# A change to a kernel

A Trainium2 kernel in raw Bass. Each change is traced through the code before it is run; then its result is given, and at the end why.

## The inputs

From the reference program:

~~~python
D_MODEL = 1024
BATCH = 1
SEQ = 2048
DEPTH = 1
CHUNK = 64
Q_BLOCK = 128
ATT_HEADS = 4
ATT_HEAD_DIM = 64
ATT_V_DIM = 2 * ATT_HEAD_DIM
ATT_QK_WIDTH = 2 * ATT_HEADS * ATT_HEAD_DIM
ATT_WIDTH = ATT_HEADS * ATT_V_DIM
CONV_WIDTH = D_MODEL // 2
CONV_K = 3
ROPE_THETA = 500000.0
ROPE_DIM = ATT_HEAD_DIM // 4
NORM_EPS = 1e-6
SUBLN_EPS = 1e-5
N_BRANCH = 2
SPLIT_SIZES = (ATT_QK_WIDTH, ATT_QK_WIDTH, ATT_WIDTH, ATT_WIDTH,
               CONV_WIDTH, CONV_WIDTH, CONV_WIDTH, CONV_WIDTH,
               D_MODEL, D_MODEL)
IN_WIDTH = sum(SPLIT_SIZES)
kernel_name = "hybrid_diffattn_shortconv_gated_block"
_drawn_inputs = setup_inputs
def setup_inputs(seed: int = 0) -> dict:
    key = jax.random.key(seed)
    ks = jax.random.split(key, 16)
    f32 = jnp.float32
    x = jax.random.normal(ks[0], (BATCH, SEQ, D_MODEL), f32)
    positions = jnp.broadcast_to(jnp.arange(SEQ, dtype=jnp.int32)[None, :], (BATCH, SEQ))
    pre_norm_w = 1.0 + 0.02 * jax.random.normal(ks[1], (DEPTH, D_MODEL), f32)
    w_in = jax.random.normal(ks[2], (DEPTH, D_MODEL, IN_WIDTH), f32) * D_MODEL ** -0.5
    merge_bias = 0.01 * jax.random.normal(ks[3], (DEPTH, N_BRANCH, D_MODEL), f32)
    lambda_q1 = 0.1 * jax.random.normal(ks[4], (DEPTH, ATT_HEAD_DIM), f32)
    lambda_k1 = 0.1 * jax.random.normal(ks[5], (DEPTH, ATT_HEAD_DIM), f32)
    lambda_q2 = 0.1 * jax.random.normal(ks[6], (DEPTH, ATT_HEAD_DIM), f32)
    lambda_k2 = 0.1 * jax.random.normal(ks[7], (DEPTH, ATT_HEAD_DIM), f32)
    subln_w = 1.0 + 0.02 * jax.random.normal(ks[8], (DEPTH, ATT_V_DIM), f32)
    w_att_out = jax.random.normal(ks[9], (DEPTH, ATT_WIDTH, D_MODEL), f32) * ATT_WIDTH ** -0.5
    conv_w = jax.random.normal(ks[10], (DEPTH, CONV_K, 1, CONV_WIDTH), f32) * CONV_K ** -0.5
    w_conv_out = jax.random.normal(ks[11], (DEPTH, CONV_WIDTH, D_MODEL), f32) * CONV_WIDTH ** -0.5
    w_out = jax.random.normal(ks[12], (DEPTH, D_MODEL, D_MODEL), f32) * D_MODEL ** -0.5
    post_norm_w = 1.0 + 0.02 * jax.random.normal(ks[13], (DEPTH, D_MODEL), f32)
    return {"x": x, "positions": positions, "pre_norm_w": pre_norm_w, "w_in": w_in,
            "merge_bias": merge_bias, "lambda_q1": lambda_q1, "lambda_k1": lambda_k1,
            "lambda_q2": lambda_q2, "lambda_k2": lambda_k2, "subln_w": subln_w,
            "w_att_out": w_att_out, "conv_w": conv_w, "w_conv_out": w_conv_out,
            "w_out": w_out, "post_norm_w": post_norm_w}
def setup_inputs(seed=0):
    import zlib
    import numpy as np
    out = dict(_drawn_inputs(seed))
    spreads = {}
    factors = {'merge_bias': 8.0,
     'lambda_k1': 3.875,
     'lambda_q2': 4.14,
     'subln_w': 5.938,
     'post_norm_w': 3.885}
    for name, (base, spread) in spreads.items():
        noise = np.random.default_rng([zlib.crc32(name.encode()), seed]).standard_normal(out[name].shape)
        drawn = base * np.exp(spread * noise) if base else spread * noise
        out[name] = __import__('jax').numpy.asarray(drawn.astype(out[name].dtype))
    for name, factor in factors.items():
        out[name] = (out[name] * factor).astype(out[name].dtype)
    return out
~~~

## The kernel

This version passes the check below. Parts that the changes do not touch are left out, as marked.

~~~python
from contextlib import ExitStack
import numpy as np
import concourse.bass as bass
import concourse.mybir as mybir
from concourse.alu_op_type import AluOpType as ALU
ACT = mybir.ActivationFunctionType
F32 = mybir.dt.float32
F32R = mybir.dt.float32r
I32 = mybir.dt.int32
AX_X = mybir.AxisListType.X
P = 128
D = 1024
S = 2048
KT = D // P
CHUNK_SHIFT = 6
VH = 4
SH = 2 * VH
HD = 64
VD = 128
WIDTH = 512
ROPE = HD // 4
HALF = ROPE // 2
# ... lines 23 to 30 left out
BLK = 512
NB = S // BLK
NT = S // P
QPB = BLK // P
QK_TILES = 8
Z_TILES = 4
CONV_TILES = 16
GATE_TILES = 16
# ... lines 39 to 42 left out
LINE = QK_TILES + Z_TILES + CONV_TILES
CONV_P = Z_TILES
QK_P = CONV_P + CONV_TILES
PIECES = GATE_TILES + KT
QK_ORDER = (0, 4, 1, 5, 2, 6, 3, 7)
SEQ = [(p, b) for p in range(LINE - 2) for b in range(NB)] + [
    (p, b) for b in (1, 2, 3, 0) for p in (LINE - 2, LINE - 1)]
AT = {pb: i for i, pb in enumerate(SEQ)}
# ... lines 51 to 55 left out
TILES = VH * NT
PAIRS = TILES // 2
QB = 2 * P
UNITS = GATE_TILES * NB
PER_UNIT = 3 * KT
# ... lines 61 to 66 stand in the diff
def kind_of(p):
    return "z" if p < CONV_P else "conv" if p < QK_P else "qk"
def place_of(p):
    return p if p < CONV_P else (p - CONV_P) % 4 if p < QK_P else tile_of(p) % 4
def stores_of(p):
    if kind_of(p) == "conv":
        return 1 if place_of(p) == 3 else 0
    if kind_of(p) == "qk":
        return 4 if place_of(p) == 0 else len(segments(place_of(p)))
    return 1
def segments(j):
    at, out = (j - 1) * P, []
    while at < j * P:
        to = min(j * P, (at // REST + 1) * REST)
        out.append((at - (j - 1) * P, to - (j - 1) * P, at // REST * HD + ROPE + at % REST))
        at = to
# ... lines 83 to 88 stand in the diff
    return (i % 4, i // 4 + 1) if i < 8 else (i % 2, 3 + (i - 8) // 2)
def x_user_before(i):
    return None if i < 4 else i - 4 if i < 10 else i - 2
class Plan:
# ... lines 93 to 112 left out
    def tile(self, G):
        pair, i = divmod(G, NT)
# ... lines 115 to 121 left out
        return not self.causal or c == self.chunks(G)[-1][0]
    def before(self, G):
# ... lines 124 to 129 stand in the diff
        return self.uses(G, c) and (G % NT == 0 or not self.uses(G - 1, c))
    def last_use(self, G, c):
        return self.uses(G, c) and (G % NT == NT - 1 or not self.uses(G + 1, c))
# ... lines 133 to 164 left out
def build(nc, t):
    with ExitStack() as whole:
        def sem(name):
            return whole.enter_context(nc.semaphore(name))
        def held(name, shape, dt=F32, ctx=whole):
            return ctx.enter_context(nc.sbuf_tensor(name, shape, dt))
        def scratch(name, shape):
            return nc.dram_tensor(name, shape, F32, kind="Internal").ap()
        bank = [whole.enter_context(nc.psum_tensor(f"bank{i}", [P, 512], F32)) for i in range(8)]
        qk_s = scratch("qk_s", [2, 2, WIDTH, S])
        v_s = scratch("v_s", [2, S, WIDTH])
        z_s = scratch("z_s", [WIDTH, S])
        cv_s = scratch("cv_s", [2, WIDTH, S])
        gate_s = scratch("gate_s", [2 * D, S])
# ... lines 179 to 182 left out
        split_s = scratch("split_s", [PIECES, P, 2, D])
# ... lines 184 to 194 left out
        room = ExitStack()
# ... lines 196 to 209 left out
        stage = [held(f"stage{i}", [P, 2, BLK], F32, kept) for i in range(4)]
# ... lines 211 to 229 left out
        tmp = [held(f"tmp{i}", [P, BLK], F32, kept) for i in range(3)]
# ... lines 231 to 234 left out
        held("cu_place", [P, S + 8], F32, kept)
        cos_t = held("cos_t", [P, S], F32, kept)
        sin_t = held("sin_t", [P, S], F32, kept)
# ... lines 238 to 249 stand in the diff
        mx = held("mx", [P, 2, NB], F32, room)
        m2 = held("m2", [P, 2], F32, room)
        nbias = [held(f"nbias{b}", [P, 2], F32, room) for b in range(2)]
# ... lines 253 to 274 left out
        wa, br, wo_hi, wo_lo, wo_raw, ring = [None] * KT, [None] * KT, [None] * KT, [None] * KT, [None] * KT, [None] * RING
# ... lines 276 to 307 left out
        post_w = held("post_w", [P, D], F32, late)
# ... lines 309 to 319 left out
        consts_ready = sem("consts_ready")
# ... lines 321 to 337 left out
        hi_done, sig_done = sem("hi_done"), sem("sig_done")
# ... lines 339 to 342 left out
        stored = [sem(f"stored{i}") for i in range(4)]
        kc_in, fills_ready = sem("kc_in"), sem("fills_ready")
        k_loaded = [sem(f"k_loaded{i}") for i in range(NB)]
        v_loaded = [sem(f"v_loaded{i}") for i in range(NB)]
        q_loaded = [sem(f"q_loaded{i}") for i in range(2)]
        z_loaded = [sem(f"z_loaded{i}") for i in range(2)]
        qk_done, scored, reduced, nb_ready = sem("qk_done"), sem("scored"), sem("reduced"), sem("nb_ready")
# ... lines 350 to 353 left out
        pv_done, sq_done, ss_done, ln_done, r_done = (
            sem("pv_done"), sem("sq_done"), sem("ss_done"), sem("ln_done"), sem("r_done"))
        o_normed, o_gated, o_hi_done, o_lo_done = (
            sem("o_normed"), sem("o_gated"), sem("o_hi_done"), sem("o_lo_done"))
        att_stored = [sem(f"att_stored{i}") for i in range(2)]
        unit_w = [sem(f"unit_w{i}") for i in range(2)]
        ht_in = [sem(f"ht_in{i}") for i in range(KT // 2)]
        ht_free, unit_done, gate_out = sem("ht_free"), sem("unit_done"), sem("gate_out")
        gate_stored = [sem(f"gate_stored{i}") for i in range(2)]
        wa_in = [sem(f"wa_in{i}") for i in range(4)]
        wo_in = [sem(f"wo_in{i}") for i in range(KT // 2)]
        wo_hi_done, wo_lo_done = sem("wo_hi_done"), sem("wo_lo_done")
        br_in = [sem(f"br_in{half}") for half in range(2)]
        post_in = sem("post_in")
        ring_loaded = [sem(f"ring_loaded{i}") for i in range(RING)]
        gate_ready = sem("gate_ready")
        y_done, y_gated, m_sum, m_hi_done, m_lo_done = (
            sem("y_done"), sem("y_gated"), sem("m_sum"), sem("m_hi_done"), sem("m_lo_done"))
        f_done, f_sq, f_sum, f_root, f_recip, f_scaled, f_out = (
            sem("f_done"), sem("f_sq"), sem("f_sum"), sem("f_root"), sem("f_recip"),
            sem("f_scaled"), sem("f_out"))
        y_stored = [sem(f"y_stored{i}") for i in range(RING)]
# ... lines 376 to 395 left out
        def ring_at(n, i):
            return (n * USES + i) % RING
        def ring_count(n, i):
            return (n * USES + i) // RING + 1
        def rows_before(n, i):
            return sum(x % USES >= 2 * KT for x in range((n * USES + i) % RING, n * USES + i, RING))
        @block.sync
        def _(sp):
            def load_x(i):
                before = x_user_before(i)
                if before is not None:
                    sp.wait_ge(x_normed, before + 1)
                sp.dma_start(x_in[x_place(i)[0]][:], t["x"][i * P:(i + 1) * P, :]).then_inc(x_loaded[x_place(i)[0]], 16)
            load_x(0)
# ... lines 410 to 417 stand in the diff
                    sp.wait_ge(w_lo_done, p + 3)
                    sp.wait_ge(w_hi_done, p + 3)
# ... lines 420 to 459 left out
            def before_tile(p):
# ... lines 461 to 470 left out
                if p == QK_P:
                    for s_ in piece_stored:
                        sp.wait_ge(s_, 16 * PIECES // 2)
                    sp.dma_start(cos_t[:], rope_s[0]).then_inc(table_in, 16)
# ... lines 475 to 500 stand in the diff
                if qa is not None:
                    store_piece(qa)
                    load_piece(qb)
                for b in range(NB):
                    store_block(p, b)
                if qb is not None:
# ... lines 507 to 522 stand in the diff
                for half in range(2):
                    for at in (0, HD):
                        sp.dma_start(q_st[B % 2][at:at + HD, half].bitcast(F32),
                                     qk_s[0, half, pair * P:(pair + 1) * P, qs].rearrange("(h j) n -> j h n", h=2)
                                     ).then_inc(q_loaded[B % 2], 16)
            def load_unit(u):
                if u >= 4:
                    sp.wait_ge(unit_done, u - 1)
                sp.dma_start(unit_weights(u)[:].bitcast(F32),
                             split_s[u % GATE_TILES].rearrange("p s (k c) -> p s k c", k=KT)).then_inc(unit_w[u % 2], 16)
            for p in (LINE - 2, LINE - 1):
                before_tile(p)
            for i, (p, b) in enumerate(SEQ[-2 * NB:]):
                store_block(p, b)
                if i == 1:
                    sp.wait_ge(proj_done, AT[LINE - 1, 1] + 1)
                    for s_ in stored:
                        sp.wait_ge(s_, 16 * stores_before(FIRST_PAIR_P))
                    sp.wait_ge(ht_stored, 16 * (NB - 1))
# ... lines 542 to 565 stand in the diff
                sp.dma_start(gate_s[g * P:(g + 1) * P, bb * BLK:(bb + 1) * BLK], gate_st[u % 2][:]
                             ).then_inc(gate_stored[u % 2], 16)
            def load_h(bb, k):
                sp.dma_start(h_slot(bb, k).bitcast(F32), ht_s[bb - 1][:, k]).then_inc(ht_in[k // 2], 16)
            def store_att(plan, B):
                pair, ti = plan.tile(2 * B)
                sp.wait_ge(o_lo_done, B + 1)
                sp.dma_start(att_s[:, pair * VD:(pair + 1) * VD, ti // 2 * QB:ti // 2 * QB + QB]
                             .rearrange("s p e -> p s e"), o_st[B % 2][:]).then_inc(att_stored[B % 2], 16)
            def load_branch(n, k):
                b = NB - 1 - n
                src = (att_s, cv_s)[k // 4]
                sp.dma_start(br[k][:].bitcast(F32),
                             src[:, k % 4 * P:(k % 4 + 1) * P, b * BLK:(b + 1) * BLK].rearrange("s p n -> p s n")
                             ).then_inc(br_in[k // 4], 16)
# ... lines 581 to 586 stand in the diff
                    bb, g = divmod(u, GATE_TILES)
                    if g == GATE_TILES - 1 and i == 5 and bb < NB - 1:
# ... lines 589 to 601 left out
            def attend(plan):
                gates((0, LEAD))
                for R in plan.rounds:
                    G = R + 1
                    pair = G // NT
# ... lines 607 to 611 left out
                    if R % 2 == 0 and 2 <= R <= TILES:
                        B = R // 2 - 1
# ... lines 614 to 618 left out
                    if R % 2 == 1 and 3 <= R <= TILES + 1:
                        B = (R - 3) // 2
                        gone = [c // BLK for c in range(0, S, BLK)
                                if plan.last_use(2 * B, c) or plan.last_use(2 * B + 1, c)]
                        if gone:
                            sp.wait_ge(pv_done, B + 1)
                        if gone and 2 * B >= TILES - NT:
                            for s_ in att_stored:
# ... lines 627 to 635 stand in the diff
                                load_branch(0, 2)
                                load_branch(0, 3)
                                load_wa(3)
                    for turn, score, value, part in plan.round(R):
                        gates(part)
                        if score and plan.last_use(G, score[0]):
# ... lines 642 to 671 stand in the diff
                place = ring_at(n, 2 * KT + o)
# ... lines 673 to 695 stand in the diff
                    ring_load(n, i)
                if n < NB - 1:
# ... lines 698 to 739 left out
        def _(pe):
# ... lines 741 to 756 left out
            for i in range(NT):
# ... lines 758 to 762 left out
                b, cs = columns(i)
# ... lines 764 to 770 left out
            for p, b in SEQ:
                pe.wait_ge(w_hi_done, p + 5)
                pe.wait_ge(w_lo_done, p + 5)
                pe.wait_ge(dve_done, done_at(p - 2, b) if p >= 2 else NT - NB + (b + 1))
# ... lines 775 to 779 left out
            def attend(plan):
# ... lines 781 to 794 stand in the diff
                                     ).then_inc(qk_done, 1)
                def turn(G, c, wide):
# ... lines 797 to 805 left out
                def values(G, c, wide):
                    B = G // 2
# ... lines 808 to 819 stand in the diff
                        step(0, 0, True, False)
                    for k in range(max(c // P, 1), (c + wide) // P):
                        for x in range(3):
                            step(k, x, False, False)
                    if (c + wide) // P - 1 == last:
                        step(0, 1, False, False)
                        step(0, 2, False, True).then_inc(pv_done, 1)
# ... lines 827 to 837 left out
                def gates(part):
                    for x in range(part[0], part[1]):
                        u, i = divmod(x, PER_UNIT)
                        k, term = divmod(i, 3)
                        bb, g = divmod(u, GATE_TILES)
                        if i == 0:
                            pe.wait_ge(unit_w[u % 2], 16 * (u // 2 + 1))
                            if u >= 2:
                                pe.wait_ge(gate_out, u - 1)
                        if bb and g == 0 and term == 0 and k % 2 == 0:
                            pe.wait_ge(ht_in[k // 2], 32 * bb)
                        mm = nc.tensor.matmul(bank[2 + u % 2][:], unit_weights(u)[:, term // 2, k, :],
# ... lines 850 to 854 left out
                pe.wait_ge(dve_done, done_at(LINE - 2, 3))
                gates((0, LEAD))
                pe.wait_ge(dve_done, done_at(LINE - 1, 0))
# ... lines 858 to 872 left out
            for n in range(NB):
# ... lines 874 to 888 left out
                def rows(o, ks):
                    i, half = divmod(o, 2)
# ... lines 891 to 910 left out
        def _(act):
            def norm_root(i):
                place, count = x_place(i)
                act.wait_ge(x_loaded[place], 16 * count)
                if i >= 2:
                    act.wait_ge(x_turned, 2 * (i - 1))
                nc.scalar.activation(x_n[i % 2][:], x_in[place][:], ACT.Square,
                                     accum_out=sums[:, 0, i:i + 1]).then_inc(x_squared, 1)
                act.wait_ge(x_squared, i + 1)
                nc.scalar.activation(sums[:, 1, i:i + 1], sums[:, 0, i:i + 1], ACT.Sqrt, bias=eps[:],
                                     scale=1.0 / D).then_inc(x_rooted, 1)
            def ht_split(i):
                b, cs = columns(i)
                for g in range(2):
                    act.wait_ge(x_turned, 2 * i + g + 1)
# ... lines 926 to 941 stand in the diff
                    act.wait_ge(proj_done, (p - 1) * NB)
                act.wait_ge(raw_loaded[p % 2], 16 * (p // 2 + 1))
                nc.scalar.activation(w[p % 2][:, 0], raw[p % 2][:].rearrange("p (k c) -> p k c", k=KT), ACT.Copy
# ... lines 945 to 958 left out
            def split_piece(q):
# ... lines 960 to 964 left out
                nc.scalar.activation(piece[q % 2][:, 0], piece_raw[:], ACT.Copy).then_inc(piece_hi_done, 1)
# ... lines 966 to 972 left out
                    nc.scalar.activation(sin_z[:], sin_z[:], ACT.Sin, scale=rope_cols[:, 1:2]).then_inc(table_sin, 1)
# ... lines 974 to 987 stand in the diff
                    elif p > CONV_P + 3:
                        act.wait_ge(dve_done, done_at(p - 4, b + 2))
# ... lines 990 to 1003 stand in the diff
                before_tile(p)
# ... lines 1005 to 1071 left out
            def merge(n):
                def sigmoids(m):
                    for half in range(2):
                        o = 2 * m + half
                        act.wait_ge(ring_loaded[ring_at(n, o)], 16 * ring_count(n, o))
# ... lines 1077 to 1080 left out
                for m in range(KT):
                    if m + 1 < KT:
                        sigmoids(m + 1)
                    if n and m == 0:
# ... lines 1085 to 1093 stand in the diff
                        act.wait_ge(f_done, n * 8 + (o + 1))
                        if n or o:
                            act.wait_ge(f_sq, n * 8 + o)
                        nc.scalar.activation(squares[:], bank[4 + o % 4][:], ACT.Square,
                                             accum_out=y_ss[i % 2][:, half:half + 1]).then_inc(f_sq, 1)
                    act.wait_ge(f_sum, n * QPB + (i + 1))
                    nc.scalar.activation(y_ss[i % 2][:, 3:4], y_ss[i % 2][:, 2:3], ACT.Sqrt, bias=eps[:],
                                         scale=1.0 / D).then_inc(f_root, 1)
# ... lines 1102 to 1104 left out
        def _(dve):
            def norm(i):
                dve.wait_ge(x_rooted, i + 1)
                nc.vector.reciprocal(sums[:, 2, i:i + 1], sums[:, 1, i:i + 1]).then_inc(x_recip, 1)
                dve.wait_ge(x_recip, i + 1)
                if i >= 2:
                    dve.wait_ge(x_turned, 2 * (i - 1))
                nc.vector.scalar_tensor_tensor(out=x_n[i % 2][:], in0=x_in[x_place(i)[0]][:], scalar=sums[:, 2, i:i + 1],
                                               in1=norm_w[:], op0=ALU.mult, op1=ALU.mult).then_inc(x_normed, 1)
            def ht_split(i):
                b, cs = columns(i)
                for g in range(2):
                    dve.wait_ge(ht_hi_done, 2 * i + g + 1)
                    nc.vector.tensor_tensor(ht[b][:, 4 * g:4 * g + 4, 1, cs],
                                            bank[2 * (i % 2) + g][:].rearrange("p (k n) -> p k n", k=4),
                                            ht[b][:, 4 * g:4 * g + 4, 0, cs].bitcast(F32), ALU.subtract
# ... lines 1121 to 1135 stand in the diff
                    ht_split(i + 2)
                if i + 4 < NT:
                    norm(i + 4)
                dve.wait_ge(v_hi_out, i + 1)
                nc.vector.tensor_tensor(stage[i % 4][:, 1, :].bitcast(F32R), bank[4 + i % 4][:],
                                        stage[i % 4][:, 0, :], ALU.subtract).then_inc(dve_done, 1)
            def tile_w(p):
                dve.wait_ge(w_hi_done, p + 5)
                nc.vector.tensor_tensor(w[p % 2][:, 1], raw[p % 2][:].rearrange("p (k c) -> p k c", k=KT),
                                        w[p % 2][:, 0].bitcast(F32), ALU.subtract).then_inc(w_lo_done, 1)
# ... lines 1146 to 1176 left out
            def chunk_ids():
# ... lines 1178 to 1197 left out
                nc.vector.tensor_reduce(flags[:, 3, 0:1], flags[:, 2, 0:NT - 1], AX_X, ALU.min).then_inc(flag_step, 1)
# ... lines 1199 to 1204 left out
                    chunk_ids()
            def put_out(p, b):
# ... lines 1207 to 1214 stand in the diff
                if kind == "z":
                    dve.wait_ge(sig_done, p * NB + (b + 1))
                    nc.vector.tensor_tensor(hi, bk[:], hi, ALU.mult).then_inc(dve_done, 1)
                elif kind == "qk" and j > 0:
                    dve.wait_ge(hi_done, AT[p, b] - QK_P * NB + CONV_TILES + 1)
                    nc.vector.tensor_tensor(lo.bitcast(F32R), bk[:], hi, ALU.subtract).then_inc(dve_done, 1)
# ... lines 1221 to 1240 left out
                elif j == 2:
# ... lines 1242 to 1245 left out
                    nc.vector.tensor_scalar(t0, x[0], tap[0], None, ALU.mult).then_inc(tap0, 1)
                    dve.wait_ge(tap0, nth)
                    nc.vector.scalar_tensor_tensor(out=t0, in0=x[1], scalar=tap[1], in1=t0, op0=ALU.mult,
                                                   op1=ALU.add).then_inc(tap1, 1)
                    dve.wait_ge(tap1, nth)
                    nc.vector.scalar_tensor_tensor(out=t0, in0=x[2], scalar=tap[2], in1=t0, op0=ALU.mult,
# ... lines 1252 to 1258 stand in the diff
                    dve.wait_ge(sig_done, Z_TILES * NB + nth)
                    nc.vector.tensor_tensor(t0, bk[:], t0, ALU.mult).then_inc(silu_done, 1)
                    dve.wait_ge(silu_done, nth)
                    nc.vector.tensor_tensor(t0, t0, lo, ALU.mult).then_inc(cv_done, 1)
                    dve.wait_ge(hi_done, nth)
                    nc.vector.tensor_tensor(lo.bitcast(F32R), t0, hi, ALU.subtract).then_inc(dve_done, 1)
# ... lines 1265 to 1281 left out
            nc.vector.tensor_scalar(lam[:, 4:5], lam[:, 4:5], LAMBDA_INIT, None, ALU.add).then_inc(lam_step, 1)
            dve.wait_ge(lam_step, 4)
# ... lines 1284 to 1291 stand in the diff
                        dve.wait_ge(turned, plan.before(G - 2) + min(c // BLK + 1, len(plan.chunks(G - 2))))
                        dve.wait_ge(combined, G - 1)
# ... lines 1294 to 1298 left out
                    dve.wait_ge(qk_done, o + 1)
# ... lines 1300 to 1368 left out
            for n in range(NB):
                for m in range(KT):
                    for half in range(2):
# ... lines 1372 to 1375 left out
                        nc.vector.tensor_tensor(r, bank[o % 4][:], r, ALU.mult).then_inc(y_gated, 1)
                    dve.wait_ge(y_gated, n * 2 * KT + 2 * (m + 1))
                    ra, rc = ring[ring_at(n, 2 * m)][:], ring[ring_at(n, 2 * m + 1)][:]
                    nc.vector.tensor_tensor(ra, ra, rc, ALU.add).then_inc(m_sum, 1)
# ... lines 1380 to 1411 stand in the diff
                          (head + ROPE + np.arange(REST)).ravel()])
    q0, k0, z0, b0, c0, u0, zc0, g0 = 0, 512, 1536, 2048, 2560, 3072, 3584, 4096
# ... lines 1414 to 1449 left out
~~~

## The check

Each version is built for the chip and then run in the instruction-level simulator with its race detector on. The run must end, and the outputs must be finite and agree with the reference within bounds. A version can fail by a data race, a semaphore race, a deadlock, NaN or inf, wrong values, a read of memory that it has not written, or a refusal by the build. The simulator fills memory that was never written with NaN and refuses most reads of bytes that still belong to an earlier tile.

## Change 1, to the kernel above

~~~diff
--- before.py
+++ after.py
@@ -61,6 +61,7 @@
 LEAD = 2 * PER_UNIT
 K_IN, V_IN, Q_IN = 2 * 16, 2 * 16, 4 * 16
 RING = 5
+WO_AT = ((), (), (0,), (1,), (2,), (3,), (4, 5), (6, 7))
 USES = 2 * KT + 2 * QPB
 def tile_of(p):
     return p + Z0 if p < QK_P else QK_ORDER[p - QK_P]
@@ -83,6 +84,12 @@
     return out
 def stores_before(p):
     return NT // 4 + sum(stores_of(x) for x in range(p))
+def stage_at(p, b):
+    return (2, 3, 0, 1)[(AT[p, b] - AT[LINE - 2, 1]) % 4] if p >= LINE - 2 else b
+def stored_before(p, b):
+    return NT // 4 + sum(stores_of(x) for x, y in SEQ[:AT[p, b]] if stage_at(x, y) == stage_at(p, b))
+def stored_in_all(i):
+    return NT // 4 + sum(stores_of(x) for x, y in SEQ if stage_at(x, y) == i)
 def done_at(p, b):
     return NT + AT[p, b] + 1
 def x_place(i):
@@ -124,6 +131,10 @@
         return sum(len(self.chunks(x)) for x in range(G))
     def masks_before(self, G):
         return sum(self.masked(x, c) for x in range(G) for c, _ in self.chunks(x))
+    def slot(self, G, c):
+        return c // BLK if G < TILES // 2 else NB - 1 - c // BLK
+    def next_keys(self, G, c):
+        return S - BLK - c if G // NT == 1 else c
     def uses(self, G, c):
         return c < self.keys(G)
     def first_use(self, G, c):
@@ -238,12 +249,12 @@
         kept.close()
         kc = held("kc", [P, S], F32, room)
         q_st = [held(f"q_st{b}", [P, 2, 2, QB], F32R, room) for b in range(2)]
-        k_sl = [held(f"k_sl{i}", [P, 2, BLK], F32R, room) for i in range(NB)]
+        k_sl = {i: held(f"k_sl{i}", [P, 2, BLK], F32R, room) for i in (3, 0, 1, 2)}
         sub = ExitStack()
         first_w = [held(f"first_w{i}", [P, 2, KT, P], F32R, sub) for i in range(2)]
         sub.close()
         at_lo = held("at_lo", [P, NT, QB], F32R, room)
-        v_sl = [held(f"v_sl{i}", [P, 2, QPB, VD], F32R, room) for i in range(NB)]
+        v_sl = {i: held(f"v_sl{i}", [P, 2, QPB, VD], F32R, room) for i in (3, 0, 1, 2)}
         mask = [held(f"mask{b}", [P, BLK], F32, room) for b in range(2)]
         zeros = held("zeros", [P, BLK], F32, room)
         gate_st = [held(f"gate_st{b}", [P, BLK], F32, room) for b in range(2)]
@@ -410,8 +421,8 @@
             sp.dma_start(norm_w[:], t["pre_norm_w"].to_broadcast([P, D])).then_inc(norm_in, 16)
             for i in range(4):
                 sp.dma_start(wv_raw[i][:], t["w_v"][i]).then_inc(wv_loaded[i], 16)
-                if i < 3:
-                    load_x(i + 1)
+            for i in range(1, 4):
+                load_x(i)
             def load_tile(p):
                 n = tile_of(p)
                 if p >= 2:
@@ -475,26 +486,27 @@
                     sp.dma_start(sin_t[:], rope_s[1]).then_inc(table_in, 16)
             def store_block(p, b):
                 kind, j = kind_of(p), place_of(p)
+                st = stage_at(p, b)
                 cs = slice(b * BLK, (b + 1) * BLK)
                 if kind == "conv" and j != 3:
                     return
                 sp.wait_ge(dve_done, done_at(p, b))
                 if kind == "z":
-                    sp.dma_start(z_s[p * P:(p + 1) * P, cs], stage[b][:, 0, :]).then_inc(stored[b], 16)
+                    sp.dma_start(z_s[p * P:(p + 1) * P, cs], stage[st][:, 0, :]).then_inc(stored[st], 16)
                 elif kind == "conv":
                     c0 = (p - CONV_P) // 4 * P
-                    sp.dma_start(cv_s[:, c0:c0 + P, cs].rearrange("s p e -> p s e"), stage[b][:]
-                                 ).then_inc(stored[b], 16)
+                    sp.dma_start(cv_s[:, c0:c0 + P, cs].rearrange("s p e -> p s e"), stage[st][:]
+                                 ).then_inc(stored[st], 16)
                 elif j:
                     for lo, hi, row in segments(j):
                         sp.dma_start(qk_s[tile_of(p) // 4, :, row:row + hi - lo, cs].rearrange("s p e -> p s e"),
-                                     stage[b][lo:hi]).then_inc(stored[b], 16)
+                                     stage[st][lo:hi]).then_inc(stored[st], 16)
                 else:
                     for half in range(2):
                         rows = qk_s[tile_of(p) // 4, half, :, cs].rearrange("(h r) n -> h r n", r=HD)
                         for a in range(2):
-                            sp.dma_start(rows[:, a * HALF:(a + 1) * HALF, :], stage[b][a * HD:(a + 1) * HD, half, :]
-                                         ).then_inc(stored[b], 16)
+                            sp.dma_start(rows[:, a * HALF:(a + 1) * HALF, :], stage[st][a * HD:(a + 1) * HD, half, :]
+                                         ).then_inc(stored[st], 16)
             for p in range(LINE - 2):
                 qa, qb = pieces_at(p)
                 before_tile(p)
@@ -507,16 +519,18 @@
                     store_piece(qb)
                     if qb + 1 < PIECES:
                         load_piece(qb + 1)
-            def load_k(pair, c):
+            def load_k(plan, pair, c):
+                i = plan.slot(pair * NT, c)
                 for half in range(2):
-                    sp.dma_start(k_sl[c // BLK][half * HD:(half + 1) * HD].bitcast(F32),
+                    sp.dma_start(k_sl[i][half * HD:(half + 1) * HD].bitcast(F32),
                                  qk_s[1, half, pair * P:(pair + 1) * P, c:c + BLK].rearrange("(h j) n -> j h n", h=2)
-                                 ).then_inc(k_loaded[c // BLK], 16)
-            def load_v(pair, c):
+                                 ).then_inc(k_loaded[i], 16)
+            def load_v(plan, pair, c):
+                i = plan.slot(pair * NT, c)
                 for half in range(2):
-                    sp.dma_start(v_sl[c // BLK][:, half].bitcast(F32),
+                    sp.dma_start(v_sl[i][:, half].bitcast(F32),
                                  v_s[half, c:c + BLK, pair * VD:(pair + 1) * VD].rearrange("(t p) e -> p t e", p=P)
-                                 ).then_inc(v_loaded[c // BLK], 16)
+                                 ).then_inc(v_loaded[i], 16)
             def load_q(plan, B):
                 pair, ti = plan.tile(2 * B)
                 qs = slice(ti // 2 * QB, ti // 2 * QB + QB)
@@ -542,24 +556,24 @@
                     sp.wait_ge(table_stored, 48)
                     sp.dma_start(kc[:], chunk_s.to_broadcast([P, S])).then_inc(kc_in, 16)
                     load_q(Plan(True), 0)
-                    load_k(0, 0)
+                    load_k(Plan(True), 0, 0)
                     load_q(Plan(True), 1)
                 if i == 3:
                     sp.wait_ge(proj_done, AT[LINE - 1, 2] + 1)
                     load_unit(0)
-                    load_v(0, 0)
+                    load_v(Plan(True), 0, 0)
                     load_unit(1)
                     for c in range(BLK, S, BLK):
-                        load_k(0, c)
+                        load_k(Plan(True), 0, c)
                 if i == 6:
                     sp.wait_ge(proj_done, AT[LINE - 2, 0] + 1)
                     load_unit(2)
                     for c in range(BLK, S, BLK):
-                        load_v(0, c)
+                        load_v(Plan(True), 0, c)
             sp.wait_ge(proj_done, AT[LINE - 1, 0] + 1)
             load_unit(3)
-            for s_ in stored:
-                sp.wait_ge(s_, 16 * stores_before(LINE))
+            for i, s_ in enumerate(stored):
+                sp.wait_ge(s_, 16 * stored_in_all(i))
             def store_gate(u):
                 g, bb = u % GATE_TILES, u // GATE_TILES
                 sp.wait_ge(gate_out, u + 1)
@@ -581,6 +595,25 @@
             def load_wa(m):
                 sp.dma_start(wa[m][:].bitcast(F32), split_s[GATE_TILES + m].rearrange("p s (k c) -> p s k c", k=KT)
                              ).then_inc(wa_in[wa_group(m)], 16)
+            def ring_load(n, i):
+                b = NB - 1 - n
+                place = ring_at(n, i)
+                g = n * USES + i - RING
+                if g >= 0:
+                    was_n, was = divmod(g, USES)
+                    if was >= 2 * KT:
+                        sp.wait_ge(y_stored[place], 16 * rows_before(n, i))
+                    elif was % 2:
+                        sp.wait_ge(m_sum, was_n * KT + was // 2 + 1)
+                    else:
+                        sp.wait_ge(m_lo_done, was_n * KT + was // 2 + 1)
+                if i < 2 * KT:
+                    r0 = (i % 2) * D + (i // 2) * P
+                    src = gate_s[r0:r0 + P, b * BLK:(b + 1) * BLK]
+                else:
+                    r0 = b * BLK + (i - 2 * KT) // 2 * P
+                    src = t["x"][r0:r0 + P, (i % 2) * 512:(i % 2) * 512 + 512]
+                sp.dma_start(ring[place][:], src).then_inc(ring_loaded[place], 16)
             def gates(part):
                 for x in range(part[0], part[1]):
                     u, i = divmod(x, PER_UNIT)
@@ -627,9 +660,9 @@
                                 sp.wait_ge(s_, 16 * NT // 2)
                         for c in gone:
                             if 2 * B < TILES - NT:
-                                load_v(2 * B // NT + 1, c * BLK)
+                                load_v(plan, 2 * B // NT + 1, plan.next_keys(2 * B, c * BLK))
                             elif c:
-                                load_branch(0, (None, 7, 0, 1)[c])
+                                load_branch(0, (None, 1, 0, 7)[c])
                             if c == 1 and 2 * B >= TILES - NT:
                                 for s_ in att_stored:
                                     sp.wait_ge(s_, 16 * (PAIRS - NT // 2 + 2) // 2)
@@ -642,30 +675,16 @@
                             c = score[0] // BLK
                             if pair < VH - 1:
                                 sp.wait_ge(qk_done, 2 * (plan.before(G) + c + 1))
-                                load_k(pair + 1, score[0])
+                                load_k(plan, pair + 1, plan.next_keys(G, score[0]))
                             elif c:
                                 sp.wait_ge(qk_done, 2 * (plan.before(G) + c + 1))
-                                load_branch(0, 3 + c)
+                                load_branch(0, 7 - c)
+                sp.wait_ge(qk_done, 2 * plan.before(TILES))
+                for s_ in gate_stored:
+                    sp.wait_ge(s_, 16 * (UNITS - 6) // 2)
+                ring_load(0, 0)
+                ring_load(0, 1)
             by_plan(sp, attend)
-            def ring_load(n, i):
-                b = NB - 1 - n
-                place = ring_at(n, i)
-                g = n * USES + i - RING
-                if g >= 0:
-                    was_n, was = divmod(g, USES)
-                    if was >= 2 * KT:
-                        sp.wait_ge(y_stored[place], 16 * rows_before(n, i))
-                    elif was % 2:
-                        sp.wait_ge(m_sum, was_n * KT + was // 2 + 1)
-                    else:
-                        sp.wait_ge(m_lo_done, was_n * KT + was // 2 + 1)
-                if i < 2 * KT:
-                    r0 = (i % 2) * D + (i // 2) * P
-                    src = gate_s[r0:r0 + P, b * BLK:(b + 1) * BLK]
-                else:
-                    r0 = b * BLK + (i - 2 * KT) // 2 * P
-                    src = t["x"][r0:r0 + P, (i % 2) * 512:(i % 2) * 512 + 512]
-                sp.dma_start(ring[place][:], src).then_inc(ring_loaded[place], 16)
             def store_rows(n, o):
                 sp.wait_ge(f_out, n * 8 + (o + 1))
                 r0 = (NB - 1 - n) * BLK + o // 2 * P
@@ -673,23 +692,31 @@
                 sp.dma_start(t["out"][r0:r0 + P, (o % 2) * 512:(o % 2) * 512 + 512],
                              ring[place][:]).then_inc(y_stored[place], 16)
             store_gate(UNITS - 1)
+            sp.wait_ge(pv_done, PAIRS)
+            for i in range(2, RING):
+                ring_load(0, i)
             sp.wait_ge(unit_done, UNITS)
-            sp.wait_ge(pv_done, PAIRS)
+            def load_wo(k):
+                sp.dma_start(wo_raw[k][:], t["w_out"][k * P:(k + 1) * P, :]).then_inc(wo_in[k // 2], 16)
+            load_wa(4)
+            for s_ in att_stored:
+                sp.wait_ge(s_, 16 * PAIRS // 2)
+            load_wo(0)
+            load_wo(1)
+            load_wa(5)
             for s_ in gate_stored:
                 sp.wait_ge(s_, 16 * UNITS // 2)
-            for i in range(RING):
-                ring_load(0, i)
-                if i < 4:
-                    load_wa(4 + i)
             for i in range(RING, 2 * KT):
                 ring_load(0, i)
                 if i == RING:
-                    for s_ in att_stored:
-                        sp.wait_ge(s_, 16 * PAIRS // 2)
-                if i < RING + KT:
-                    k = i - RING
-                    sp.dma_start(wo_raw[k][:], t["w_out"][k * P:(k + 1) * P, :]).then_inc(wo_in[k // 2], 16)
-                if i == RING + KT:
+                    load_wa(6)
+                    load_wo(2)
+                    load_wo(3)
+                elif i == RING + 1:
+                    load_wa(7)
+                elif i < RING + 6:
+                    load_wo(i - RING + 2)
+                elif i == RING + 7:
                     sp.dma_start(post_w[:], t["post_norm_w"].to_broadcast([P, D])).then_inc(post_in, 16)
             for n in range(NB):
                 for i in range(2 * KT, 2 * KT + RING):
@@ -781,14 +808,14 @@
                 def score(G, c, wide, h):
                     ti = plan.tile(G)[1]
                     if h == 0 and plan.first_use(G, c):
-                        pe.wait_ge(k_loaded[c // BLK], (G // NT + 1) * K_IN)
+                        pe.wait_ge(k_loaded[plan.slot(G, c)], (G // NT + 1) * K_IN)
                     if G % 2 == 0 and c == 0 and h == 0:
                         pe.wait_ge(q_loaded[G // 2 % 2], (G // 4 + 1) * Q_IN)
                     o = 2 * (plan.before(G) + c // BLK) + h
                     if o >= 3:
                         pe.wait_ge(scored, o - 2)
                     out = bank[score_bank[o % 3]][:, 0:wide]
-                    k = k_sl[c // BLK][:, h, 0:wide]
+                    k = k_sl[plan.slot(G, c)][:, h, 0:wide]
                     qs = slice(ti % 2 * P, ti % 2 * P + P)
                     nc.tensor.matmul(out, q_st[G // 2 % 2][:, 0, h, qs], k, start=True, stop=False)
                     nc.tensor.matmul(out, q_st[G // 2 % 2][:, 1, h, qs], k, start=False, stop=True
@@ -808,12 +835,12 @@
                     last = max(plan.keys(G - 1), plan.keys(G)) // P - 1
                     pe.wait_ge(at_lo_done, plan.before(G) + c // BLK + 1)
                     if plan.first_use(G, c) or plan.first_use(G - 1, c):
-                        pe.wait_ge(v_loaded[c // BLK], (G // NT + 1) * V_IN)
+                        pe.wait_ge(v_loaded[plan.slot(G, c)], (G // NT + 1) * V_IN)
                     if c == 0 and B:
                         pe.wait_ge(o_normed, B)
                     def step(k, x, start, stop):
                         q0 = P if plan.causal and k == last else 0
-                        v = v_sl[c // BLK if k else 0][:, x // 2, k % QPB, :]
+                        v = v_sl[plan.slot(G, k * P // BLK * BLK)][:, x // 2, k % QPB, :]
                         return nc.tensor.matmul(bank[7][:, q0:QB], v, (at_lo if x == 1 else at_hi)[:, k, q0:QB],
                                                 start=start, stop=stop)
                     if c == 0:
@@ -926,16 +953,21 @@
                     nc.scalar.activation(ht[b][:, 4 * g:4 * g + 4, 0, cs],
                                          bank[2 * (i % 2) + g][:].rearrange("p (k n) -> p k n", k=4), ACT.Copy
                                          ).then_inc(ht_hi_done, 1)
-            act.wait_ge(consts_ready, 4)
-            norm_root(0)
-            norm_root(1)
-            for r in range(4):
+            def split_wv(r):
                 act.wait_ge(wv_loaded[r], 16)
                 nc.scalar.activation(wv_hi[:, 2 * r:2 * r + 2, :], wv_raw[r][:].rearrange("p (k c) -> p k c", k=2),
                                      ACT.Copy).then_inc(w_hi_done, 1)
+            nc.scalar.preload_act_table_set("sqrt_and_others")
+            act.wait_ge(consts_ready, 4)
+            norm_root(0)
+            split_wv(0)
+            split_wv(1)
             ht_split(0)
+            split_wv(2)
+            split_wv(3)
+            norm_root(1)
+            ht_split(1)
             norm_root(2)
-            ht_split(1)
             norm_root(3)
             def tile_w(p):
                 if p >= 2:
@@ -974,14 +1006,15 @@
             def put_out(p, b):
                 kind, j = kind_of(p), place_of(p)
                 bk = bank[4 * (p % 2) + b]
+                st = stage_at(p, b)
                 if kind == "conv" and j < 3:
                     return
                 if not (kind == "qk" and j == 0):
                     act.wait_ge(proj_done, AT[p, b] + 1)
                 if kind != "conv":
-                    act.wait_ge(stored[b], 16 * stores_before(p))
+                    act.wait_ge(stored[st], 16 * stored_before(p, b))
                 if kind == "z":
-                    nc.scalar.activation(stage[b][:, 0, :], bk[:], ACT.Sigmoid).then_inc(sig_done, 1)
+                    nc.scalar.activation(stage[st][:, 0, :], bk[:], ACT.Sigmoid).then_inc(sig_done, 1)
                 elif kind == "conv":
                     if b >= 2:
                         act.wait_ge(dve_done, done_at(p, b - 2))
@@ -990,14 +1023,14 @@
                     nth = (p - CONV_P) // 4 * NB + (b + 1)
                     nc.scalar.activation(tmp[b % 2][:], bk[:], ACT.Sigmoid).then_inc(sig_done, 1)
                     act.wait_ge(cv_done, nth)
-                    nc.scalar.activation(stage[b][:, 0, :].bitcast(F32R), tmp[b % 2][:], ACT.Copy
+                    nc.scalar.activation(stage[st][:, 0, :].bitcast(F32R), tmp[b % 2][:], ACT.Copy
                                          ).then_inc(hi_done, 1)
                 elif j == 0:
                     act.wait_ge(rot_sum, (p - QK_P) * NB + (b + 1))
-                    nc.scalar.activation(stage[b][:, 0, :].bitcast(F32R), tmp[0][:], ACT.Copy
+                    nc.scalar.activation(stage[st][:, 0, :].bitcast(F32R), tmp[0][:], ACT.Copy
                                          ).then_inc(hi_done, 1)
                 else:
-                    nc.scalar.activation(stage[b][:, 0, :].bitcast(F32R), bk[:], ACT.Copy
+                    nc.scalar.activation(stage[st][:, 0, :].bitcast(F32R), bk[:], ACT.Copy
                                          ).then_inc(hi_done, 1)
             for p in range(LINE - 2):
                 qa, qb = pieces_at(p)
@@ -1085,9 +1118,9 @@
                         act.wait_ge(f_done, n * 8)
                     act.wait_ge(m_sum, n * KT + (m + 1))
                     nc.scalar.activation(m_hi[:, m, :], ring[ring_at(n, 2 * m)][:], ACT.Copy).then_inc(m_hi_done, 1)
-                    if n == 0:
-                        act.wait_ge(wo_in[m // 2], 32)
-                        nc.scalar.activation(wo_hi[m][:], wo_raw[m][:], ACT.Copy).then_inc(wo_hi_done, 1)
+                    for k in WO_AT[m] if n == 0 else ():
+                        act.wait_ge(wo_in[k // 2], 32)
+                        nc.scalar.activation(wo_hi[k][:], wo_raw[k][:], ACT.Copy).then_inc(wo_hi_done, 1)
                 for i in range(QPB):
                     for half in range(2):
                         o = 2 * i + half
@@ -1121,15 +1154,19 @@
                                             ).then_inc(ht_lo_done, 1)
             dve.wait_ge(norm_in, 16)
             dve.wait_ge(consts_ready, 4)
-            norm(0)
-            norm(1)
-            for r in range(4):
+            def split_wv(r):
                 dve.wait_ge(w_hi_done, r + 1)
                 nc.vector.tensor_tensor(wv_lo[:, 2 * r:2 * r + 2, :], wv_raw[r][:].rearrange("p (k c) -> p k c", k=2),
                                         wv_hi[:, 2 * r:2 * r + 2, :].bitcast(F32), ALU.subtract).then_inc(w_lo_done, 1)
+            norm(0)
+            split_wv(0)
+            split_wv(1)
             ht_split(0)
+            split_wv(2)
+            split_wv(3)
+            norm(1)
+            ht_split(1)
             norm(2)
-            ht_split(1)
             norm(3)
             for i in range(NT):
                 if i + 2 < NT:
@@ -1207,8 +1244,7 @@
                 kind, j = kind_of(p), place_of(p)
                 bk = bank[4 * (p % 2) + b]
                 cs = slice(b * BLK, (b + 1) * BLK)
-                hi, lo = stage[b][:, 0, :], stage[b][:, 1, :]
-                uses = stores_before(p) * 16
+                hi, lo = stage[stage_at(p, b)][:, 0, :], stage[stage_at(p, b)][:, 1, :]
                 nth = ((p - CONV_P) // 4 if kind == "conv" else p - QK_P) * NB + (b + 1)
                 if kind == "conv" or j == 0:
                     dve.wait_ge(dve_done, done_at(p, b) - 1)
@@ -1252,7 +1288,7 @@
                                                    op1=ALU.add).then_inc(tap2, 1)
                     dve.wait_ge(tap2, nth)
                     dve.wait_ge(proj_done, AT[p, b] + 1)
-                    dve.wait_ge(stored[b], uses)
+                    dve.wait_ge(stored[b], 16 * stored_before(p, b))
                     nc.vector.tensor_tensor(lo, bk[:], t0, ALU.mult).then_inc(dve_done, 1)
                 else:
                     t0 = tmp[b % 2][:]
@@ -1284,8 +1320,7 @@
             nc.vector.tensor_tensor(lam[:, 0:1], lam[:, 5:6], lam[:, 4:5], ALU.subtract).then_inc(lam_step, 1)
             dve.wait_ge(lam_step, 5)
             dve.wait_ge(fills_ready, 2)
-            for s_ in stored:
-                dve.wait_ge(s_, 16 * stores_before(LINE))
+            dve.wait_ge(stored[3], 16 * stored_in_all(3))
             def attend(plan):
                 def mask_max(G, c, wide, h):
                     if G >= 2:
@@ -1380,32 +1415,34 @@
                     dve.wait_ge(m_hi_done, n * KT + (m + 1))
                     nc.vector.tensor_tensor(m_lo[:, m, :], ra, m_hi[:, m, :].bitcast(F32), ALU.subtract
                                             ).then_inc(m_lo_done, 1)
-                    if n == 0:
-                        dve.wait_ge(wo_hi_done, m + 1)
-                        nc.vector.tensor_tensor(wo_lo[m][:], wo_raw[m][:], wo_hi[m][:].bitcast(F32), ALU.subtract
+                    for k in WO_AT[m] if n == 0 else ():
+                        dve.wait_ge(wo_hi_done, k + 1)
+                        nc.vector.tensor_tensor(wo_lo[k][:], wo_raw[k][:], wo_hi[k][:].bitcast(F32), ALU.subtract
                                                 ).then_inc(wo_lo_done, 1)
                 if n == 0:
                     dve.wait_ge(post_in, 16)
                 for i in range(QPB):
                     ss = y_ss[i % 2]
+                    def weigh(half):
+                        bk = bank[4 + (2 * i + half) % 4][:]
+                        nc.vector.tensor_tensor(bk, bk, post_w[:, half * 512:half * 512 + 512], ALU.mult
+                                                ).then_inc(f_scaled, 1)
+                    dve.wait_ge(f_sq, n * 8 + 2 * i + 1)
+                    weigh(0)
                     dve.wait_ge(f_sq, n * 8 + 2 * (i + 1))
                     nc.vector.tensor_tensor(ss[:, 2:3], ss[:, 0:1], ss[:, 1:2], ALU.add).then_inc(f_sum, 1)
+                    weigh(1)
                     dve.wait_ge(f_root, n * QPB + (i + 1))
                     nc.vector.reciprocal(ss[:, 2:3], ss[:, 3:4]).then_inc(f_recip, 1)
                     dve.wait_ge(f_recip, n * QPB + (i + 1))
                     for half in range(2):
                         o = 2 * i + half
-                        bk = bank[4 + o % 4][:]
-                        nc.vector.scalar_tensor_tensor(out=bk, in0=bk, scalar=ss[:, 2:3],
-                                                       in1=post_w[:, half * 512:half * 512 + 512], op0=ALU.mult,
-                                                       op1=ALU.mult).then_inc(f_scaled, 1)
-                    for half in range(2):
-                        o = 2 * i + half
                         place, count = ring_at(n, 2 * KT + o), ring_count(n, 2 * KT + o)
                         dve.wait_ge(f_scaled, n * 8 + (o + 1))
                         dve.wait_ge(ring_loaded[place], 16 * count)
-                        nc.vector.tensor_tensor(ring[place][:], bank[4 + o % 4][:], ring[place][:], ALU.add
-                                                ).then_inc(f_out, 1)
+                        nc.vector.scalar_tensor_tensor(out=ring[place][:], in0=bank[4 + o % 4][:], scalar=ss[:, 2:3],
+                                                       in1=ring[place][:], op0=ALU.mult, op1=ALU.add
+                                                       ).then_inc(f_out, 1)
 def feature_order():
     head = np.arange(SH)[:, None] * HD
     one = np.concatenate([(head + np.arange(HALF)).ravel(), (head + HALF + np.arange(HALF)).ravel(),
~~~

### Trace

1. Hunks in order.
 - WO_AT: new table for `wo` splits.
 - `stage_at`, `stored_before`, `stored_in_all`: new `stage` and `stored` indices.
 - `Plan.slot`, `next_keys`: mirrored K and V slots.
 - `k_sl`, `v_sl`: allocated in the order 3, 0, 1, 2.
 - SP start: x loads after all `wv_raw` loads.
 - `store_block`: `stage[st]`. `load_k`, `load_v`: by slot.
 - Tail of the projections: `stored_in_all` per semaphore.
 - `ring_load` moved up; ring 0 and 1 loaded inside `attend`, 2 to 4 after `pv_done`; branch indices changed; `wa`, `wo`, `post_w` loads reordered.
 - PE: `k_sl`, `v_sl` by slot.
 - ACT and DVE: start reordered, a table preload; `put_out` by `stage_at`; WO_AT loops; DVE waits only `stored[3]`; output weighting in PSUM.

2. Staging. LINE = 28, so the last eight entries are (26,1),(27,1),(26,2),(27,2),(26,3),(27,3),(26,0),(27,0). `stage_at` gives 2,3,0,1,2,3,0,1; earlier tiles give b. Both tiles have place 3; with REST taken as HD − ROPE = 48, `segments(3)` has 3 runs. For (26,1), `stored_before` is 4 plus all earlier stores of stage 2, the old `stores_before(26)`. For (26,3) it is that plus 3, the stores of (26,1). Could a partial count of a later store meet a wait? ACT writes a stage only after its whole earlier total arrived, so a later store is never in flight beside an earlier one of that stage. DVE's `lo` follows `hi_done`, so the same wait covers it. The store reads `stage[st]` after `done_at(p, b)`. Closed.

3. `uses` is removed; its printed reader became `16 * stored_before(p, b)`. Convolution tiles lie below 26, so stage equals b and the count is the old one. Lines 1221 to 1240 are left out.

4. Slots. TILES = 64, so G < 32 is direct and G ≥ 32 mirrored. Pair 0 to 1: c = 512 reloads c = 512, slot 1. Pair 1 to 2: c = 1536 in slot 3; `next_keys` is 2048 − 512 − 1536 = 0, and `slot(32, 0)` is 3. Pair 2 to 3: same c, same mirrored slot. So each reload lands in the slot just freed, and each slot is loaded once a pair, which fits `(G // NT + 1) * K_IN`. In `step`, k = 5 gives `5*128//512*512` = 512, the chunk in turn, and k = 0 gives chunk 0. K is overwritten after `qk_done` of that last use, V after `pv_done` of the tile pair. SP still loads in the same rounds, so no new cycle: PE at G = 32, c = 0 waits on a load issued in an earlier round, in the causal plan that of G = 19.

5. Branches over freed slots. Call the old addresses A0..A3 and B0..B3. Formerly c = 1,2,3 of K took br 4,5,6 over A1..A3, and V took br 7,0,1 over B1..B3. Now slots 0,1,2 stand at A1..A3 and B1..B3. In pair 3, c = 3,2,1 is slot 0,1,2; `7 - c` gives 4,5,6 and `(None, 1, 0, 7)[c]` gives 7,0,1. Each address receives the same br as before. Consistent.

6. Does the rotation move an early load onto live bytes? K slot 0 moves from A0 to A1, loaded at i = 1; V slot 0 from B0 to B1, loaded at i = 3. From the start of `kc`, `kc` 8 KiB, `q_st` 8 and K 16 fill 0–32 KiB; `at_lo` 32–48; V 48–64. Blocks are finished in the order 1, 2, 3, 0, and a block of `ht` holds KT·2·512·4 = 32 KiB. If `kc` starts where `ht[1]` does, with `ht[2]` behind it, all of K lies in the first and all of V in the second, and `proj_done` for (27,1) and (27,2) frees them. The bases stand in left-out lines, so this is a fit, not a proof.

7. Start. ACT: root(0), splits 0 and 1, `ht_split(0)`, splits 2 and 3, root(1), `ht_split(1)`, root(2), root(3). DVE mirrors it: norm(0) needs `x_rooted` 1; split r needs `w_hi_done` r+1; norm(1) needs `x_rooted` 2, which ACT gives before its `ht_split(1)`. `norm_root(2)` waits `x_turned` 2, already needed by `ht_split(0)`. No cycle. All four splits still precede the tile counts starting at 5. The preload touches no operand; the Trainium skill does not describe that builder call.

8. Early ring. `ring_load(0, 0)` and `(0, 1)` read gate rows g = 0 and 8 of block 3, units 48 and 56. The wait is 16·58/2 = 464, 29 stores a semaphore: even units 0..56, odd 1..57. Unit 58 reuses `gate_st[0]`, so its store should follow completion of 56; the guarding ACT line is left out. Rings 2, 3, 4 read g = 1, 9, 2: units 49, 57, 50, covered. Ring 5 reads unit 58, after the full `gate_stored` wait. For the destinations, `qk_done` ends q and K reads and `pv_done` ends V reads; the ring addresses are left out.

9. Merge loads. Ring 5 waits `m_lo_done` 1, which needs rings 0 and 1 and `wa[0]`, all issued earlier. `wo` 0,1 precede; 2,3 come at i = 5; 4..7 at i = 7..10; `post_w` at 12. `WO_AT` asks for k 0 at m 2 and k 7 at m 7, in ascending order, so `wo_hi_done` of k+1 matches. Ring 10 waits `m_sum` 3, before ACT's m = 6 asks for `wo` 5. Ring 15 waits `m_lo_done` 6, which needs no later load. No cycle in the printed lines.

10. Output. `weigh(0)` waits `f_sq` 2i+1, so ACT has read that bank; ACT then reads the next bank, so the PSUM bank rule of the Trainium skill's PSUM page holds. It has one PSUM and one SBUF input and a 4-byte PSUM write: legal. `weigh(1)` follows both squares. `f_scaled` rises twice per i, matching o+1. The last op computes bank·ss + ring, with bank already weighted: the old value. `f_recip` orders the scalar. Does `f_sum` of i+2 overwrite `ss[:, 2:3]` under its reader? Its squares need banks reused from i, released by `f_out` in PE lines left out.

11. DVE now waits only `stored[3]`. Stages 0 and 1 carry (26,0) and (27,0), perhaps still being stored when DVE or ACT first writes room buffers. `mask` and `zeros` start 64 KiB past the start of `kc`; whether an early buffer covers stages 0 to 2 depends on lines 196 to 209 and 253 to 274. The remap ends stage 3 at (27,3), two blocks early, which suits an overlap with stage 3 only. It stays open.

12. Forecast: no fault is certain. The riskiest new access is the first attention write over a stage, guarded only by `dve.wait_ge(stored[3], 16 * stored_in_all(3))`; the second is the early ring load, covered by the 464 count and `qk_done`. Slot, branch, stage and load counts all agree, so a pass is expected, with a data race as the alternative.

Verdict before the run: it passes the check (chance of passing: 75 in 100).

### Result

The version failed with a semaphore race.

~~~text
SemaphoreRace: SP (I-560) increments semaphore 195:unit_w0 from 16 to 32 and is not ordered after PE (I-6462)'s wait for it >= 16, which can be met by SP (I-537) (incremented it to 16) and also by this update: on hardware the wait may pass after either.
~~~

## Trying a fix

SP's I-537 is `load_unit(0)`, issued at i = 3; I-560 is `load_unit(2)`, issued at i = 6. Both add 16 to unit_w0, while PE waits for 16 before unit 0. Formerly (27,3) reused `stage[3]` and waited for the store of (26,3), issued at i = 4 behind the load, and (26,0) came after it. With `stage_at`, the waits of (26,3), (27,3), (26,0) and (27,0) count stores of i = 0, 1, 2, 3, all issued before `load_unit(0)`. Thus `dve_done` no longer shows that unit 0 landed. `load_unit(3)` repeats the slip on unit_w1 after `load_unit(1)`. Each second load needs its increment ordered after the first load's. A wait in `load_unit` for units 2 and 3 supplies both and leaves the rotation alone; later units have `unit_done`.

~~~diff
--- before.py
+++ after.py
@@ -543,4 +543,6 @@
                 if u >= 4:
                     sp.wait_ge(unit_done, u - 1)
+                elif u >= 2:
+                    sp.wait_ge(unit_w[u % 2], 16)
                 sp.dma_start(unit_weights(u)[:].bitcast(F32),
                              split_s[u % GATE_TILES].rearrange("p s (k c) -> p s k c", k=KT)).then_inc(unit_w[u % 2], 16)
~~~

Each new wait is met by a load that SP has already issued, so it cannot close a cycle, and it orders the increment from 16 to 32 after the one to 16. No count or space changes. The remaining risk is a second fault hidden so far: a first attention write over a stage guarded only by `stored[3]`, or an early ring load, whose addresses rest on left-out lines. A pass is likelier. Chance of passing: 77 in 100.

The patched version passed the check.

The run confirms that two waits in `load_unit` end the semaphore race and that SP's start still finishes; the patched version was not run on a chip. The patch cures the fault and keeps the rotation of the stages. It gives up a little freedom: SP holds unit 2, and the V loads behind it, until unit 0 has landed. The same branch mends units 1 and 3, but no run tested that half alone.

## Why change 1 failed

The Trainium skill's DMA page gives the hazard: where two DMAs in flight share a semaphore, a wait for the first one's count can pass too early, since the later one's early engine increments can fill in for those the earlier one still lacks. An increment beyond a wait's count is safe when it is ordered after that wait, or after the increments that the wait counted. The try's "Each second load needs its increment ordered after the first load's" names only the second of these two ways.

Before the change, the protection ran through ACT's `act.wait_ge(stored[b], 16 * stores_before(p))`, then DVE's `dve_done`, then SP's wait in `store_block`. It rested on queue order: a store's semaphore write lands after the earlier writes of the same DMA engine, so it held only for engines that the load and the store share. Without that chain PE could start unit 0 on a chip with incomplete weights; this was not run there.

The trace in hindsight. Step 2 went wrong by omission. It closed staging with "ACT writes a stage only after its whole earlier total arrived", checking only the stage buffers and `stored`. It took for granted that the old wait ordered nothing else.

Listing the old and new store behind the ACT wait of (27,3), and placing `load_unit(0)` after `store_block` at i = 3, would have shown the lost link. No step counted `unit_w` against `pe.wait_ge(unit_w[u % 2], 16 * (u // 2 + 1))`. Step 12's "Slot, branch, stage and load counts all agree" therefore did not cover it; its forecast of a pass was wrong, and it named only a data race as the alternative. Step 4's "no new cycle" concerns deadlock and is not contradicted.

Step 11's open worry about the lone `stored[3]` wait is not a demonstrated fault: the patched version keeps that line, and the simulator raised nothing there, which settles nothing about a chip.

To carry over. When a change loosens a buffer-reuse wait, list what else that wait ordered through the DMA queue, and recheck every semaphore that two loads in flight share against its lowest wait.
